# Hybrid block of RWKV, convolution, memory attention, differential attention and gated scans

A Trainium2 kernel in Tile, and a series of changes to it. Each change is traced through the code, then its result is given.

The kernel projects activations, kept as float32r high and low parts, with three matmuls per product, and spills the results to DRAM tiles. In the RWKV phase sixteen units pass through prep, gram and chain generators, while a `Stream` interleaves dense projections and `next_tap` advances a 31-tap depthwise convolution on ScalarE, GpSimd and VectorE. Each layer later runs chunked scans, whose pair matmuls fill `AT` and whose outputs gather in two PSUM banks called `ops`, with stream items issued by `burst`. Tile derives all semaphores from the order of the traced code and gives slots at first writes. Matmuls issued while `pinned` is set keep program order.

## The inputs

The reference program's inputs, by name, type and shape:

~~~text
x: float32 [1, 1024, 1024]
mem: float32 [1, 256, 1024]
g_norm: float32 [1, 1024]
w_in: float32 [1, 1024, 12416]
mu_shift: float32 [1, 3200]
w0: float32 [1, 1024]
w_decay_up: float32 [1, 64, 1024]
a0: float32 [1, 1024]
w_aaa_up: float32 [1, 64, 1024]
k_k: float32 [1, 1024]
k_a: float32 [1, 1024]
r_k: float32 [1, 16, 64]
gn_g: float32 [1, 1024]
gn_b: float32 [1, 1024]
w_proj_rwkv: float32 [1, 1024, 1024]
w_vres_down: float32 [0, 1024, 32]
mu_vres: float32 [0, 32]
v0: float32 [0, 1024]
w_vres_up: float32 [0, 32, 1024]
b_glu: float32 [1, 2048]
w_dw: float32 [1, 31, 1024]
b_dw: float32 [1, 1024]
ln_g: float32 [1, 1024]
ln_b: float32 [1, 1024]
w_proj_conv: float32 [1, 1024, 1024]
b_proj_conv: float32 [1, 1024]
g_mem_norm: float32 [1, 1024]
w_mem_kv: float32 [1, 1024, 2048]
w_proj_mem: float32 [1, 1024, 1024]
w_out: float32 [1, 1024, 1024]
g_final: float32 [1024]
norm_pre_2: float32 [2, 1024]
norm_post_2: float32 [2, 1024]
w_in_2: float32 [2, 1024, 4128]
w_out_2: float32 [2, 1024, 1024]
gla_wa2_fwd_2: float32 [2, 16, 128]
gla_ba_fwd_2: float32 [2, 128]
gla_wa2_bwd_2: float32 [2, 16, 128]
gla_ba_bwd_2: float32 [2, 128]
gla_norm_2: float32 [2, 64]
diff_lq1_2: float32 [2, 64]
diff_lk1_2: float32 [2, 64]
diff_lq2_2: float32 [2, 64]
diff_lk2_2: float32 [2, 64]
diff_norm_2: float32 [2, 128]
hgrn_lb_logits_2: float32 [2, 256]
hgrn_norm_2: float32 [2, 64]
~~~

## The kernel

This version passes the check below. Parts that the changes do not touch are left out, as marked.

~~~python
import math
from collections import deque
from contextlib import ExitStack, nullcontext
import numpy as np
import concourse.bass as bass
import concourse.tile as tile
from concourse import mybir
F32 = mybir.dt.float32
R32 = mybir.dt.float32r
BF16 = mybir.dt.bfloat16
U8 = mybir.dt.uint8
AF = mybir.ActivationFunctionType
ALU = mybir.AluOpType
AX = mybir.AxisListType
PSUM = bass.MemoryType.PSUM
DRAM = bass.MemoryType.DRAM
PREP = 200
KV, MB = 4, 2
STEPS, LEAD, LEAD_IN = 24, 9, 72
FIRST, SKIP, PV = 6, 14, 5
RL, CUT = 2, ((0, 512), (512, 768), (768, 1024))
GT = 11
NEED = 10
LAST = (0, 1, 6, 7, 2, 3, 4, 5)
HEADS = (slice(0, 64), slice(64, 128))
GRAM = (1, 0, 0, 1, 1, 1, 1, 1, 1, 1, 1, 1, 1, 1, 1, 1, 1, 0, 1, 0, 1, 0, 1, 0)
PREP_AT = (9, 11, 13, 15, 17, 19)
KAP = math.exp(-0.5)
_VECS = [("g_norm", 8), ("mu_shift", 25), ("w0", 8), ("a0", 8), ("k_k", 8), ("k_a", 8), ("r_k", 8),
         ("gn_g", 8), ("gn_b", 8), ("b_glu", 16), ("b_dw", 8), ("ln_g", 8), ("ln_b", 8),
         ("b_proj_conv", 8), ("g_mem_norm", 8), ("g_final", 8), ("norm_pre_2", 16), ("norm_post_2", 16)]
VOFF, _o = {}, 0
for _n, _w in _VECS:
    VOFF[_n] = _o
    _o += _w
for _n, _w in [("w_dw", 248), ("gla_ba_f", 2), ("gla_ba_b", 2), ("gla_norm", 2), ("diff_norm", 2),
               ("hgrn_norm", 2), ("lb", 4), ("lq", 2), ("lk", 2)]:
    VOFF[_n] = _o
    _o += _w
NVEC = _o
def _consts():
    C = {}
# ... lines 43 to 57 left out
    C["rst"] = np.tile((t != 0) * 1.0, (128, 8))
    for h in (1, 2, 4, 8, 16, 32):
        C[f"blk{h}"] = ((s[:, None] // (2 * h) == t[None, :] // (2 * h)) & (s[:, None] // h != t[None, :] // h)) * 1.0
    C["eps"] = np.tile(np.array([1e-6, 64e-5, 1e-5, 8 * math.log(2.0), 0, 0, 0, 0]), (128, 1))
    return C
_C = _consts()
_MASKS = np.ascontiguousarray(np.concatenate([_C.pop(f"blk{h}") for h in (1, 2, 4, 8, 16, 32)], axis=1).astype(np.float32))
# ... lines 65 to 68 left out
NCONST = _o
def _rope():
    d = 64
    inv = np.float32(10000.0) ** (-np.arange(0, d, 2, dtype=np.float32) / np.float32(d))
    ang = (np.arange(1024, dtype=np.float32)[None, :] * inv[:, None].astype(np.float32)).astype(np.float64)
    p = np.arange(128) % 64
    fr = p % 16 + 16 * (p // 32)
    sg = np.where(p % 32 < 16, -1.0, 1.0)
    return np.ascontiguousarray(np.stack([np.cos(ang)[fr], sg[:, None] * np.sin(ang)[fr]], 1).astype(np.float32))
def pack(inp):
    f = np.ascontiguousarray
    A = {}
# ... lines 81 to 83 left out
    def ctiles(w):
        n = w.shape[1] // 128
        return f(w.reshape(8, 128, n, 128).transpose(2, 1, 0, 3))
# ... lines 87 to 124 left out
GQ, GK, GV, GG, DQ, DK, DV, DG, HQ, HZF, HZB, HI, HG = 0, 1, 2, 4, 6, 10, 14, 18, 22, 24, 26, 28, 30
class Stream:
    def __init__(self, tc, items):
        self.tc, self.q, self.g = tc, deque(items), None
    def burst(self, n=1):
        while n and (self.g or self.q):
            if self.g is None:
                self.g = self.q.popleft()()
            if self.g is None or next(self.g, True):
                self.g = None
            else:
                n -= 1
    def feed(self, n, late=0):
        with self.tc.high_priority(offset=-late):
            while n > 0 and (self.g or self.q):
                if self.g is None:
                    self.g = self.q.popleft()()
                for _ in self.g or ():
                    pass
                self.g = None
                n -= 1
    def reach(self, left):
        while len(self.q) > left or (len(self.q) == left and self.g):
            self.burst()
class Kern:
    def __init__(self, tc, A, out):
        self.tc, self.nc, self.A, self.out = tc, tc.nc, A, out
        self.pinned, self.one_table, self.wlo_g, self.step = False, None, False, 4
        self.D = {}
    def tpool(self, **kw):
        return self.tc.tile_pool(reuse_waits="tile", **kw)
    def C(self, n):
        o, w = COFF[n]
        return self.const[:, o:o + w]
    def V(self, n, j=0):
        o = VOFF[n] + j
        return self.vecs[:, o:o + 1]
    def act(self, out, in_, func=AF.Copy, **kw):
        with self.tc.issue_after(self.one_table) if self.one_table and func in (AF.Ln, AF.Exp) else nullcontext():
            self.nc.scalar.activation(out=out, in_=in_, func=func, **kw)
    def tt(self, out, a, b, op, eng=None):
        (eng or self.nc.vector).tensor_tensor(out=out, in0=a, in1=b, op=op)
    def mul(self, out, a, b, eng=None):
        self.tt(out, a, b, ALU.mult, eng)
    def stt(self, out, a, s, b, op0, op1):
        self.nc.vector.scalar_tensor_tensor(out=out, in0=a, scalar=s, in1=b, op0=op0, op1=op1)
    def ts(self, out, a, s1, s2, op0=ALU.mult, op1=ALU.add, eng=None):
        (eng or self.nc.vector).tensor_scalar(out=out, in0=a, scalar1=s1, scalar2=s2, op0=op0, op1=op1)
    def lo(self, out, src, hi, eng=None):
        self.tt(out, src, hi.bitcast(F32), ALU.subtract, eng)
    def put(self, o, sl, src, eng=None):
        self.act(o[0][:, sl], src)
        self.lo(o[1][:, sl], src, o[0][:, sl], eng)
    def wtile(self, src, ks=range(8), keep=None):
        wp, r = self.wp, []
        for k in range(0, 8, 4):
# ... lines 181 to 183 left out
            raw = wp.tile([128, 4, 128], F32, tag="wraw", name="wraw", bufs=2)
            self.nc.sync.dma_start(out=raw, in_=src[:, k:k + 4])
            hi, lo = (wp.tile([128, 4, 128], R32, tag=t, name=t) if keep is None else keep(f"{t}{k}") for t in ("whi", "wlo"))
# ... lines 187 to 190 left out
    def mm3(self, ps, w, act, sl, ks=range(8), ends=None):
        first, last = (0, 7) if ends is None else ends
        for k in ks:
            (hi, lo), (ah, al) = w[k], act[k]
            for i, (l, r) in enumerate(((hi, ah), (hi, al), (lo, ah))):
                self.mm(ps, l, r[:, sl], k == first and i == 0, k == last and i == 2)
    def pin(self, ins):
        if self.pinned:
            self.tc.keep_in_program_order(ins)
    def mm(self, out, lhsT, rhs, start=True, stop=True):
        self.pin(self.nc.tensor.matmul(out, lhsT=lhsT, rhs=rhs, start=start, stop=stop))
    def tr(self, out, in_):
        self.pin(self.nc.tensor.transpose(out, in_, self.C("ident")))
    def mm2(self, out, lhsT, rhs, start=True, stop=True):
        for h in HEADS:
            self.mm(out[h], lhsT[h], rhs[h], start, stop)
    def build(self, upto=("rwkv", "comb", "layer0", "out0", "layer1", "out1")):
        nc, tc = self.nc, self.tc
        with ExitStack() as es:
# ... lines 210 to 212 left out
            self.const = self.cp.tile([128, NCONST], F32, name="const")
            nc.sync.dma_start(out=self.const, in_=self.A["consts"])
            self.vecs = self.cp.tile([128, NVEC], F32, name="vecs")
            nc.sync.dma_start(out=self.vecs, in_=self.A["vecs"])
            for n in ("d_rwkv", "d_x", "d_y"):
                setattr(self, n, self.dr.tile([8, 128, 1024], F32, name=n))
# ... lines 219 to 224 left out
            with self.tpool(name="hp", bufs=1) as hp:
                self.hT = [(hp.tile([128, 1024], R32, name=f"hh{k}"), hp.tile([128, 1024], R32, name=f"hl{k}"))
# ... lines 227 to 236 left out
    def start(self, main):
        nc = self.nc
        with (self.tpool(name="nx", bufs=1) as p, self.tpool(name="nxp", bufs=1, space=PSUM) as pp,
# ... lines 240 to 242 left out
            ss = [pp.tile([128, 512], F32, name=f"ss{h}") for h in range(2)]
            xs = []
            for k in range(8):
                x = p.tile([128, 1024], F32, name=f"x{k}")
                nc.sync.dma_start(out=x, in_=self.A["xT"][:, k])
                xs.append(x)
                sq = p.tile([128, 1024], F32, tag="sq", bufs=2, name="sq")
# ... lines 250 to 252 left out
            rs = p.tile([128, 1024], F32, name="rs")
# ... lines 254 to 270 left out
    def derived(self, name, j, n, a, b):
        t, o = self.cp.tile([128, n], F32, name="c_" + name), VOFF[name] + j
        self.ts(t, self.vecs[:, o:o + n], a, b)
        return t
    def eps(self, i):
        o, _ = COFF["eps"]
        return self.const[:, o + i:o + i + 1]
    def spill(self, name):
        if name not in self.D:
            self.D[name] = self.dr.tile([128, 1024], F32, name=name)
        return self.D[name]
    def project(self, wsrc, evac, dst=None, halves=(0, 1)):
        w = self.wtile(wsrc)
        for h in halves:
            sl = slice(h * 512, h * 512 + 512)
            ps = self.fl.tile([128, 512], F32, tag="fl", name="ps")
# ... lines 287 to 294 left out
    def staged(self):
        return self.stg.tile([128, 512], F32, tag="st", name="st")
    def p_shift(self, j, dst=None, out=None):
        mu, om = self.V("mu_shift", j), self.omu[:, j:j + 1]
        last = self.stg.tile([128, 1], F32, tag="last", name="last", bufs=2)
        def evac(h, sl, ps):
            t = self.staged() if out is None else out[:, sl]
            self.act(t, ps, scale=om)
            self.stt(t[:, 1:512], ps[:, 0:511], mu, t[:, 1:512], ALU.mult, ALU.add)
            if h == 0:
                self.act(last, ps[:, 511:512])
            else:
                self.stt(t[:, 0:1], last, mu, t[:, 0:1], ALU.mult, ALU.add)
            return t
        return self.project(self.A["w_in"][j], evac, dst)
    def p_silu(self, w, dst):
        def evac(h, sl, ps):
            t = self.staged()
            self.act(t, ps, AF.Tanh, scale=0.5)
            self.stt(t, t, 1.0, ps, ALU.add, ALU.mult)
            return t
        return self.project(w, evac, dst)
    def p_silu_le(self, w, dst, halves=(0, 1)):
# ... lines 318 to 326 left out
        return self.project(w, evac, dst, halves)
    def p_func(self, w, dst, func=AF.Copy, halves=(0, 1), **kw):
        def evac(h, sl, ps):
            t = self.staged()
            self.act(t, ps, func, **kw)
            return t
        return self.project(w, evac, dst, halves)
    def p_rope(self, w, dst, scale):
        if self.rot is None:
            self.rot = self.rope(self.s1, ("Vst1", "AT1"))
        def evac(h, sl, ps):
            x, sw = self.staged(), self.staged()
            self.act(x, ps, scale=scale)
            self.nc.vector.stream_shuffle(out=sw, in_=x, mask=[(i + 16) % 32 for i in range(32)])
            self.mul(sw, sw, self.rot[1][:, sl], eng=self.nc.gpsimd)
            self.mul(x, x, self.rot[0][:, sl], eng=self.nc.gpsimd)
            self.tt(x, x, sw, ALU.add)
            return x
        return self.project(w, evac, dst)
    def p_glu(self, i, dst):
        ts = []
        def gate(h, sl, ps):
            t = self.staged()
            self.act(t, ps, AF.Tanh, scale=0.5, bias=self.hbg[:, i:i + 1])
            self.ts(t, t, 0.5, 0.5)
            ts.append(t)
        def evac(h, sl, ps):
            self.stt(ts[h], ps, self.V("b_glu", i), ts[h], ALU.add, ALU.mult)
            return ts[h]
        yield from self.project(self.A["w_in"][41 + i], gate)
        yield from self.project(self.A["w_in"][33 + i], evac, dst)
        self.tap_q += [self.taps(i, h) for h in range(2)]
    def rwkv(self):
        nc, tc = self.nc, self.tc
        with ExitStack() as es, ExitStack() as es1:
# ... lines 362 to 371 left out
            self.L2 = p1.tile([128, 8, 64], F32, name="l2")
# ... lines 373 to 381 left out
            for u, U in enumerate(units):
# ... lines 383 to 387 left out
                for s in range(STEPS):
# ... lines 389 to 398 left out
                    self.next_tap()
                    done = left * (u * STEPS + s) // (16 * STEPS)
                    dense.burst(left * (u * STEPS + s + 1) // (16 * STEPS) - done)
                for g in (chain, gram, prep):
                    for _ in g:
                        pass
                self.unit_out(U)
            while self.tap_q:
                self.next_tap()
            self.pinned = False
            while len(dense.q) > 2 or dense.g:
                dense.burst()
            for h in range(2):
                for f in dense.q:
                    for _ in f(halves=(h,)):
                        pass
                for _ in self.unit_post(units[14 + h]):
                    pass
                sl = slice(h * 512, h * 512 + 512)
                for j in range(7):
                    r = p2.tile([128, 512], F32, tag="krv"[j % 3], name="ri")
                    nc.sync.dma_start(out=r, in_=self.d_rwkv[j, :, sl])
                    self.put(self.hT[j], sl, r)
            self.wlo_g, self.step = False, 4
            es1.close()
            with self.tpool(name="cl", bufs=1, side="right") as cl:
                self.conv_ln(cl, self.tp)
    def rwkv_dense(self):
        q, n = [], 0
        main, fill = list(self.rwkv_stream()), deque(self.rwkv_fillers())
        q += main[:LEAD]
        main = main[LEAD:]
        bursts = 8 * (97 - LEAD - 2)
        for u in range(-1, 16):
            new = main[2 * u:2 * u + 2] if 0 <= u < 12 else []
            q += new
            n += 8 * len(new)
            while fill and n < LEAD_IN + (bursts - LEAD_IN) * (u + 1) // 16:
                k, f = fill.popleft()
                q.append(f)
                n += 8 * k
        q += [f for _, f in fill]
        return Stream(self.tc, q), bursts
    def rwkv_fillers(self):
        for i in range(8):
            yield 2, lambda i=i: self.p_glu(i, self.spill(f"u{i}"))
            if i < 4:
                for j in (2 * i, 2 * i + 1):
                    yield 1, lambda j=j: self.p_func(self.A["w_in"][57 + j], self.spill(f"q{j}"), scale=1.0 / 16)
            else:
                for j in (2 * i - 8, 2 * i - 7):
                    yield 1, lambda j=j: self.p_silu(self.A["w_in"][65 + j], self.spill(f"mg{j}"))
        for j in range(8):
            yield 1, lambda j=j: self.p_silu(self.A["w_in"][49 + j], self.spill(f"cg{j}"))
        for b in range(3):
            for j in range(8):
                yield 1, lambda j=8 * b + j, **hs: self.p_func(self.A["w_in"][73 + j], self.spill(f"y{j}"), AF.Tanh, scale=0.5, **hs)
    def next_tap(self):
        while self.tap_q and next(self.tap_q[0], True):
            self.tap_q.popleft()
    def taps(self, i, h):
        nc, p1 = self.nc, self.r1
        u = p1.tile([128, 542], F32, tag="uh", name="uh")
        src = self.D[f"u{i}"]
        if h == 0:
            nc.gpsimd.memset(u[:, 0:30], 0.0)
            nc.sync.dma_start(out=u[:, 30:542], in_=src[:, 0:512])
            self.spill(f"uc{i}")
        else:
            nc.sync.dma_start(out=u, in_=src[:, 482:1024])
        acc = p1.tile([128, 512], F32, tag="uacc", name="uacc")
        self.act(acc, u[:, 0:512], AF.Identity, scale=self.V("w_dw", 31 * i), bias=self.V("b_dw", i))
        acg = p1.tile([128, 512], F32, tag="uacg", name="acg")
        for j in range(31 - GT, 31):
            t = acg if j == 31 - GT else p1.tile([128, 512], F32, tag="ut", name="ut")
            self.ts(t, u[:, j:j + 512], self.V("w_dw", 31 * i + j), None, ALU.mult, ALU.bypass, eng=nc.gpsimd)
            if t is not acg:
                self.tt(acg, acg, t, ALU.add, eng=nc.gpsimd)
        for j in range(1, 31 - GT):
            self.stt(acc, u[:, j:j + 512], self.V("w_dw", 31 * i + j), acc, ALU.mult, ALU.add)
            yield False
        self.tt(acc, acc, acg, ALU.add)
        nc.sync.dma_start(out=self.D[f"uc{i}"][:, h * 512:h * 512 + 512], in_=acc)
    def rwkv_stream(self):
        yield lambda: self.p_shift(24, self.spill("lora"))
        for pr in range(8):
            for n, j in (("k", 8), ("r", 0), ("v", 16)):
                yield lambda n=n, j=j, pr=pr: self.p_shift(j + pr, self.spill(f"{n}{pr}"))
            yield lambda pr=pr: self.p_silu(self.A["w_in"][25 + pr], self.spill(f"g{pr}"))
    def lead_in(self, units):
        yield from self.unit_prep(units[0])
# ... lines 490 to 498 left out
    def unit_prep(self, U):
# ... lines 500 to 502 left out
        f32 = lambda tag, pool=p1: pool.tile([128, 512], F32, tag=tag, name=tag)
        ch = lambda t: t.rearrange("p (n c) -> p n c", c=64)
        def load(tag, src, pool=p2):
            t = f32(tag, pool)
            nc.sync.dma_start(out=t, in_=src[:, sl])
            return t
# ... lines 509 to 511 left out
        wup = p2.tile([128, 256], F32, tag="wup", name="wup")
        nc.sync.dma_start(out=wup, in_=self.A["w_up"][:, pr * 256:pr * 256 + 256])
        zps = mmp.tile([128, 512], F32, tag="mm", name="zps")
# ... lines 515 to 519 left out
        aps = mmp.tile([128, 512], F32, tag="mm", name="aps")
# ... lines 521 to 527 left out
        E1 = p1.tile([128, 8, 65], F32, tag="E1", name="E1")
        ecm = p2.tile([128, 8], F32, tag="ecm", name="ecm")
# ... lines 530 to 539 left out
        gN = p2.tile([128, 8], F32, tag="gN", name="gN")
# ... lines 541 to 545 left out
        nps = mmp.tile([128, 512], F32, tag="mm", name="nps")
# ... lines 547 to 556 left out
    def unit_prep_end(self, U):
# ... lines 558 to 560 left out
        for q in range(2):
            qs = slice(4 * q, 4 * q + 4)
            AR = self.r4.tile([128, 4, 128], F32, tag="AR", name="AR")
# ... lines 564 to 576 left out
        bps = self.mmp.tile([128, 512], F32, tag="mm", name="bps")
        self.mm(bps, self.C("bones"), pb)
        yield
        bv = self.r3.tile([128, 512], F32, tag="bv", name="bv")
# ... lines 581 to 583 left out
    def unit_gram(self, U):
# ... lines 585 to 587 left out
        f32 = lambda tag, pool=p1: pool.tile([128, 512], F32, tag=tag, name=tag)
        ch = lambda t: t.rearrange("p (n c) -> p n c", c=64)
        q4 = lambda tag, pool, w=64: pool.tile([128, 4, w], F32, tag=tag, name=tag)
        psum = lambda: tp.tile([128, 512], F32, tag="t", name="tps")
        NM = p1.tile([128, 8, 2, 64], F32, tag="NM", name="NM")
        mask = lambda n: self.C(n).rearrange("p (o u c) -> p o u c", o=1, u=1).to_broadcast([128, 2, 2, 64])
        YV = f32("YV", p2)
# ... lines 595 to 600 left out
        Vst = p1.tile([128, 8, 64], F32, tag="Vst", name="Vst")
# ... lines 602 to 604 left out
        def grams(q, i):
            AR, n = U["AR"][q], 4 * q + i
            if i == 0:
                BK = p2.tile([128, 2, 4, 64], F32, tag="BK", name="BK")
# ... lines 609 to 611 left out
                MMs.append(p4.tile([128, 4, 2, 64], F32, tag="M", name="MM"))
            BK, MM = BKs[q], MMs[q]
            g = self.gp.tile([128, 2, 4, 64], F32, tag="g", name="g")
# ... lines 615 to 619 left out
        def turned(q):
            bk = p4.tile([128, 2, 4, 64], F32, tag="bT", name="bk")
# ... lines 622 to 665 left out
        N16 = p1.tile([128, 8, 16], F32, tag="N16", name="N16")
        nc.vector.tensor_reduce(out=N16, in_=n16.rearrange("p (n b t) -> p n t b", b=4, t=16), axis=AX.X, op=ALU.add)
        T16 = p1.tile([128, 8, 16], F32, tag="T16", name="T16")
        nc.vector.tensor_copy(out=T16, in_=self.C("i16").rearrange("p (o c) -> p o c", o=1).to_broadcast([128, 8, 16]))
        for s in range(15):
            w = 15 - s
            B = p2.tile([128, 8, 16], F32, tag="B", name="B")
            nc.vector.stream_shuffle(out=B[:, :, 0:w], in_=N16[:, :, s + 1:16], mask=[s] * 16 + [16 + s] * 16)
            tm = p1.tile([128, 8, 16], F32, tag="tm", name="tm")
# ... lines 675 to 684 left out
        t8 = lambda tag, pool=p1: pool.tile([128, 8, 64], F32, tag=tag, name=tag)
# ... lines 686 to 690 left out
        for lv in range(2):
# ... lines 692 to 702 left out
            TT = t8("TT", p2) if lv else T8
# ... lines 704 to 706 left out
    def unit_chain(self, U, S):
        p2, p3 = self.r2, self.r3
        gN = U["gN"]
        yps = U["y"] = self.yp.tile([128, 512], F32, tag="y", name="yps")
        if S is not None:
            S1 = p3.tile([128, 64], F32, tag="S", name="S1")
            self.act(S1, S, scale=U["ecm"][:, 0:1])
            S = S1
        for n in range(8):
            q, i = divmod(n, 4)
            AR, X, gKV = U["AR"][q][:, i], U["X"][q][:, i], U["KV"][q][:, i]
            if n % 2 == 0:
                c2 = self.chp.tile([128, 2, 256], F32, tag="ch", name="ch")
            c1 = c2[:, n % 2]
            ysl = yps[:, n * 64:n * 64 + 64]
            Z = X
            first = S is None
            if not first:
                self.mm2(c1[:, 0:64], AR[:, 0:64], S)
                Z = p2.tile([128, 64], F32, tag="Z", name="Z")
                self.tt(Z, c1[:, 0:64], X, ALU.add)
                gS = p2.tile([128, 64], F32, tag="gS", name="gS")
# ... lines 729 to 732 left out
            SA = p2.tile([128, 64], F32, tag="SA", name="SA")
# ... lines 734 to 736 left out
            Sn = p3.tile([128, 64], F32, tag="S", name="S")
            self.stt(Sn, c1[:, 128:192], gN[:, n:n + 1], gKV if first else gS, ALU.mult, ALU.add)
            self.mm2(ysl, SA, U["M"][q][:, i], first, True)
            S = U["S"] = Sn
            yield
    def unit_out(self, U):
        U["ys"] = self.rp.tile([128, 512], F32, tag="ys", name="ys", bufs=2)
        self.tt(U["ys"], U["y"], U["YV"], ALU.add)
    def unit_post(self, U):
        pr, sl, bv, ys = U["pr"], U["sl"], U["bv"], U["ys"]
        f32 = lambda tag, pool: pool.tile([128, 512], F32, tag=tag, name=tag)
        sq = f32("xc", self.rp)
        self.act(sq, ys, AF.Square)
        vps = self.mmp.tile([128, 512], F32, tag="mm", name="vps2")
# ... lines 751 to 764 left out
    def halves(self):
        return [(h, slice(h * 512, h * 512 + 512)) for h in range(2)]
    def split_in(self, src, o, sl):
        r = self.staged()
        self.nc.sync.dma_start(out=r, in_=src[:, sl])
        self.put(o, sl, r)
    def branch_tile(self, pool, b, j, O, wproj, last, ks=range(8)):
# ... lines 772 to 779 left out
        for h, sl in self.halves():
            t = pool.tile([128, 512], F32, tag="gt", name="gt")
            nc.sync.dma_start(out=t, in_=self.D[f"y{8 * b + j}"][:, sl])
            if prev:
                y = pool.tile([128, 512], F32, tag="yt", name="yt")
                nc.sync.dma_start(out=y, in_=ydst[:, sl])
            ps = self.fl.tile([128, 512], F32, tag="fl", name="ps")
# ... lines 787 to 803 left out
    def branch(self, *args):
        for _ in self.branch_tile(*args):
            pass
    def combine(self):
        nc, tc = self.nc, self.tc
        with ExitStack() as es:
            ob = es.enter_context(self.tpool(name="ob", bufs=1, side="right"))
            self.fl = es.enter_context(self.tpool(name="bfl", bufs=2, space=PSUM))
            OB = [(ob.tile([128, 1024], R32, name=f"oh{j}"), ob.tile([128, 1024], R32, name=f"ol{j}")) for j in range(8)]
# ... lines 813 to 815 left out
                def conv_in():
                    for h, sl in self.halves():
                        for j in range(8):
                            self.split_in(self.D[f"uc{j}"], OB[j], sl)
# ... lines 820 to 826 left out
            with (self.tpool(name="bt", bufs=1) as bt, self.tpool(name="b5", bufs=2) as b5,
                  self.tpool(name="bst", bufs=2, space=PSUM) as sp):
                T = [bt.tile([128, 1024], F32, name=f"t{j}") for j in range(8)]
                self.boundary(b5, sp, self.A["w_out"], OB, T, None)
    def mem_norm(self, pr, p, pp):
        nc = self.nc
        mh, ml = (pr.tile([128, 8, 256], R32, name=n) for n in ("mh", "ml"))
        xm = p.tile([128, 8, 256], F32, name="xm")
        nc.sync.dma_start(out=xm, in_=self.A["memT"])
        ss = pp.tile([128, 512], F32, tag="mt", name="ss")
        sq = p.tile([128, 8, 256], F32, name="msq")
# ... lines 838 to 840 left out
        rs = p.tile([128, 256], F32, name="mrs")
# ... lines 842 to 848 left out
    def mem_kv(self, i, mT, pp):
        j, v = divmod(i, 2)
        hd, e = divmod(j, 2)
        for n, shape in (f"mk{j}", [128, 256]), (f"mv{hd}", [128, 2, 256]):
            if n not in self.D:
                self.D[n] = self.dr.tile(shape, F32, name=n)
        w = self.wtile(self.A["w_mem_kv"][8 * v + j])
        ps = pp.tile([128, 512], F32, tag="mp", name="ps")
# ... lines 857 to 861 left out
        if v:
            tp = pp.tile([128, 512], F32, tag="mt", name="tp")
# ... lines 864 to 872 left out
    def mem(self, pool, O, burst, start):
# ... lines 874 to 876 left out
        def head(hd):
            kT, vm = [], p2.tile([128, 2, 2, 256], R32, tag="vm", name="vm")
            for e in range(2):
                r = self.staged()[:, 0:256]
                nc.sync.dma_start(out=r, in_=self.D[f"mk{2 * hd + e}"])
                kh, kl = (p1.tile([128, 256], R32, tag=t_, name=t_) for t_ in (f"kh{e}", f"kl{e}"))
# ... lines 883 to 890 left out
        def queries(hd, sl):
            q = []
            for e in range(2):
                qh, ql = (p2.tile([128, 512], R32, tag=f"{t_}{e}", name=t_) for t_ in ("qh", "ql"))
                r = self.staged()
                nc.sync.dma_start(out=r, in_=self.D[f"q{2 * hd + e}"][:, sl])
                self.act(qh, r)
                self.lo(ql, r, qh)
                q.append((qh, ql))
            return q
        def scores(q, kT, ts_):
            sc = scp.tile([128, 256], F32, tag="sc", name="sc")
# ... lines 903 to 908 left out
            nm = p2.tile([128, 4], F32, tag="nm", name="nm")
            nc.vector.reduce_max(out=nm[:, 0:1], in_=sc, axis=AX.X, negate=True)
            P = p2.tile([128, 256], F32, tag="P", name="P")
            self.act(P, sc, AF.Exp, bias=nm[:, 0:1], accum_out=nm[:, 1:2])
            nc.vector.reciprocal(out=nm[:, 2:3], in_=nm[:, 1:2])
            dg = p2.tile([128, 128], F32, tag="dg", name="dg")
            self.mul(dg, self.C("ident"), nm[:, 2:3].to_broadcast([128, 128]), eng=nc.gpsimd)
            return P, dg
        def turn(P, dg, pt, ts_):
            for m in range(2):
                self.mm(pt[m][:, ts_], P[:, m * 128:m * 128 + 128], dg)
        def split(pt):
            PT = []
            for m in range(2):
                ph, pl = (p2.tile([128, 512], R32, tag=t_, name=t_) for t_ in ("ph", "pl"))
                self.act(ph, pt[m])
                self.lo(pl, pt[m], ph)
                PT.append((ph, pl))
            return PT
        def values(hd, sl, vm, PT):
            for e in range(2):
                t = self.staged()
                nc.sync.dma_start(out=t, in_=self.D[f"mg{2 * hd + e}"][:, sl])
                ap = mmp.tile([128, 512], F32, tag="mm", name="ap")
# ... lines 933 to 942 left out
        for i in range(32 + 3):
            if i < 32:
# ... lines 945 to 948 left out
                if tt == 0:
                    q = queries(hd, sl)
                    pt = [ptp.tile([128, 512], F32, tag="pt", name="pt") for _ in range(2)]
# ... lines 952 to 964 left out
    def conv_ln(self, cl, sp):
        nc = self.nc
        hg, hb = self.hln[:, 0:8], self.hln[:, 8:16]
        f32 = lambda tag, **kw: cl.tile([128, 512], F32, tag=tag, name=tag, **kw)
        for h, sl in self.halves():
            U, acc = [], f32("acc")
            for j in range(8):
                r = f32(f"u{j}")
                nc.sync.dma_start(out=r, in_=self.D[f"uc{j}"][:, sl])
                U.append(r)
                if j:
                    self.tt(acc, U[0] if j == 1 else acc, r, ALU.add, eng=nc.gpsimd)
            st = sp.tile([128, 512], F32, tag="t", name="st")
            self.mm(st, self.C("ones"), acc)
            mean = f32("mean")
            self.act(mean, st, scale=1.0 / 1024)
            acc = f32("acc")
            for j in range(8):
                self.tt(U[j], U[j], mean, ALU.subtract)
                sq = acc if j == 0 else f32("sq", bufs=2)
                self.act(sq, U[j], AF.Square)
                if j:
                    self.tt(acc, acc, sq, ALU.add, eng=nc.gpsimd)
            st = sp.tile([128, 512], F32, tag="t", name="st")
            self.mm(st, self.C("ones"), acc)
            rs = mean
            self.act(rs, st, AF.Ln, scale=1.0 / 1024, bias=self.eps(2))
            self.act(rs, rs, AF.Exp, scale=-0.5)
            for j in range(8):
                r = U[j]
                self.mul(r, r, rs)
                t = f32("sq", bufs=2)
                self.act(t, r, AF.Tanh, scale=hg[:, j:j + 1], bias=hb[:, j:j + 1])
                self.act(r, r, AF.Identity, scale=hg[:, j:j + 1], bias=hb[:, j:j + 1])
                self.stt(r, t, 1.0, r, ALU.add, ALU.mult)
                g = f32("g", bufs=2)
                nc.sync.dma_start(out=g, in_=self.D[f"cg{j}"][:, sl])
                self.stt(r, r, 0.5, g, ALU.mult, ALU.mult)
                nc.sync.dma_start(out=self.D[f"uc{j}"][:, sl], in_=r)
    def boundary(self, p2, sp, wout, Y, T, l, wk=None):
# ... lines 1005 to 1010 left out
        for t0, t1 in ((0, 512), (512, 1024)) if l != 1 else CUT:
            sl = slice(t0, t1)
            tile_ = lambda tag, **kw: p2.tile([128, 512], F32, tag=tag, name=tag, **kw)[:, 0:t1 - t0]
            acc = [tile_(f"acc{i}", bufs=1) for i in range(2 if l is None else 1)]
            for j in range(8):
                w = kept.get(j) or self.wtile(wout[j], keep=None if wk is None or j < (2 if l else 2) else
                                              lambda t: wk.tile([128, 4, 128], R32, name=f"{t}{j}"))
                if wk is not None and j >= (2 if l else 2):
                    kept[j] = w
                ps = self.fl.tile([128, 512], F32, tag="fl", name="ps")[:, 0:t1 - t0]
# ... lines 1021 to 1038 left out
            def rstd(a, name, scale=None):
                st = sp.tile([128, 512], F32, tag="st", name="st")[:, 0:t1 - t0]
# ... lines 1041 to 1078 left out
    def layer_out(self, l):
        with ExitStack() as es:
            pool = lambda n, b, **kw: es.enter_context(self.tpool(name=n, bufs=b, **kw))
            self.logexp()
            p1, p2 = pool("e1", 1), pool("e2", 2)
            self.fl, sp = pool("efl", 2, space=PSUM), pool("est", 2, space=PSUM)
            T = [p1.tile([128, 1024], F32, name=f"t{j}") for j in range(8)]
            self.boundary(p2, sp, self.A["w_out_2"][l], self.hT, T, l, pool("ew", 1))
    def layer_stream(self, l):
        W = self.A["w_in_2"][l]
        P = lambda j, n, **kw: lambda **hs: self.p_func(W[j], self.spill(f"{n}_{l}"), **kw, **hs)
        S = lambda j, n: lambda **hs: self.p_silu_le(W[j], self.spill(f"{n}_{l}"), **hs)
# ... lines 1091 to 1104 left out
    def load(self, pool, name, sl=slice(0, 1024), tag=None):
        t = pool.tile([128, sl.stop - sl.start], F32, tag=tag or name, name="ld")
        self.nc.sync.dma_start(out=t, in_=self.D[name][:, sl])
        return t
# ... lines 1109 to 1122 left out
    def held(self, i, dt=F32):
        return self.hq.tile([128, 1024], dt, tag=f"h{i}", name=f"h{i}")
    def finish_head(self, p, psum, tag, o, ones, inv, nw, gate, sl):
        r = p.tile([128, 512], F32, tag="fr", name="fr", bufs=2)
        self.act(r, o, AF.Square)
        st = psum.tile([128, 512], F32, tag=tag, name="fst")
# ... lines 1129 to 1134 left out
    def logexp(self):
        if self.one_table:
            return
        ld = self.tc.keep_in_program_order(self.nc.scalar.preload_act_table_set("natural_log_exp_and_others"))
        self.one_table = ld.ins
    def diff_load(self, n, l, sl):
        t = self.staged()
        self.nc.sync.dma_start(out=t, in_=self.D[f"d{n}_{l}"][:, sl])
        return t
# ... lines 1144 to 1159 left out
    def diff_v(self, hd, l, psum, tag):
        vt = self.held(5).rearrange("p (n c) -> p n c", n=8)
        for h, sl in self.halves():
            x = self.diff_load(f"{hd}v", l, sl)
            tp = psum.tile([128, 512], F32, tag=tag, name="tp")
            for i in range(4):
                self.tr(tp[:, i * 128:i * 128 + 128], x[:, i * 128:i * 128 + 128])
            self.act(vt[:, 4 * h:4 * h + 4], tp.rearrange("p (n c) -> p n c", n=4))
        return vt
    def rope(self, pool, tags):
        r = [pool.tile([128, 1024], F32, tag=t, name="rope") for t in tags]
        for i in range(2):
            self.nc.sync.dma_start(out=r[i], in_=self.A["rope"][:, i])
        return r
    def diff(self, l):
        nc, tc = self.nc, self.tc
        li = 0.8 - 0.6 * math.exp(-0.3 * l)
        with ExitStack() as es:
# ... lines 1178 to 1180 left out
            lt = p1.tile([128, 8], F32, name="lt")
# ... lines 1182 to 1184 left out
            lps = opp.tile([128, 512], F32, tag="op", name="lps")
# ... lines 1186 to 1189 left out
            nw = p1.tile([128, 1], F32, name="nw")
            self.ts(nw, self.V("diff_norm", l), 1.0 - li, 0.0)
            Qz = [[p1.tile([128, 128], R32, name=f"qz{s}{c}") for c in range(2)] for s in range(2)]
# ... lines 1193 to 1196 left out
            def weights(Qs, Kd, kl, t0, D):
                P = []
# ... lines 1199 to 1201 left out
                for c in range(2):
                    sc = scp.tile([128, 1024], F32, tag="sc", name="sc")
# ... lines 1204 to 1208 left out
                    p = p3.tile([128, 1024], F32, tag="p", name="p")
# ... lines 1210 to 1215 left out
            def attend(hd, ops, half):
                (Qs, Kd, kl), vt = ops
                sl = slice(half * 512, half * 512 + 512)
                o_ps = opp.tile([128, 4, 128], F32, tag="op", name="o_ps")
                D = p2.tile([128, 4, 8], F32, tag="D", name="D")
                for tt in range(4):
                    p = weights(Qs, Kd, kl, half * 512 + tt * 128, D[:, tt])
                    wT = p2.tile([128, 8, 128], F32, tag="wT", name="wT")
                    for hb in range(2):
                        wt = wtp.tile([128, 512], F32, tag="wt", name="wt")
# ... lines 1226 to 1231 left out
                o = p2.tile([128, 4, 128], F32, tag="os", name="os")
                r = p2.tile([128, 8], F32, tag="or", name="or")
# ... lines 1234 to 1239 left out
                tp = wtp.tile([128, 512], F32, tag="wt", name="otp")
# ... lines 1241 to 1255 left out
    def p_ga(self, l, halves=(0, 1)):
        wh, wl = (self.wp.tile([128, 4, 128], R32, tag=t, name=t).rearrange("p a b -> p (a b)")[:, 0:256].rearrange(
            "p (k c) -> p k c", k=8) for t in ("whi", "wlo"))
        raw = self.wp.tile([128, 4, 128], F32, tag="wraw", name="wraw", bufs=2).rearrange("p a b -> p (a b)")
# ... lines 1260 to 1267 left out
        for h in halves:
            sl = slice(h * 512, h * 512 + 512)
            ps = self.fl.tile([128, 512], F32, tag="fl", name="ps")
# ... lines 1271 to 1276 left out
            for d in range(2):
                zp = self.fl.tile([128, 512], F32, tag="fl", name="zp")
                self.mm(zp, wa2[0:32, 128 * d:128 * d + 128], ga[0:32])
                x = self.staged()
                self.act(x, zp, AF.Identity, bias=self.V("gla_ba_b" if d else "gla_ba_f", l))
                self.nc.sync.dma_start(out=dst[d][:, sl], in_=x)
            yield
    def scans(self, l, stream):
        nc, tc = self.nc, self.tc
        with ExitStack() as es:
# ... lines 1287 to 1291 left out
            self.msk = p1.tile([128, 384], U8, name="msk")
            m = self.staged()[:, 0:384]
            nc.sync.dma_start(out=m, in_=self.A["masks"])
            nc.vector.tensor_copy(out=self.msk, in_=m)
            self.zz = p1.tile([1, 128], BF16, name="zz")
            nc.vector.memset(self.zz, 0.0)
            lb = self.lower_bounds(p1) if l else None
            count = iter(range(1000))
            def burst():
                if next(count) % SKIP:
                    stream.burst()
            self.rot = None
            left = len(stream.q)
            self.value_rows(stream, l)
            nxt = self.scan_prep(0, l, lb)
            stream.feed(PV)
            self.pinned = True
            for i in range(3):
                cur = nxt
                self.scan_levels(cur, burst)
                if i == 0:
                    stream.reach(left)
# ... lines 1314 to 1322 left out
    def value_rows(self, stream, l):
        nc = self.nc
        w = []
        for k in range(8):
            raw = self.wp.tile([128, 4, 128], F32, tag="wraw", name="wraw", bufs=2).rearrange("p a b -> p (a b)")
            nc.sync.dma_start(out=raw, in_=self.A["w_v2"][l, :, k])
            if k % 2 == 0:
                hi, lo = ((self.held(k, R32), self.held(k + 1, R32)) if k < 4 else
                          (self.s2.tile([128, 1024], R32, tag=t, name="vw") for t in ("u", "KT")))
# ... lines 1332 to 1335 left out
        rows = [self.dr.tile([128, 512], F32, name=f"sv{n}_{l}") for n in range(8)]
        self.D[f"sv_{l}"] = rows
        def tile(n):
            ts_ = slice(n * 128, n * 128 + 128)
            ps = self.fl.tile([128, 512], F32, tag="fl", name="ps")
            for k in range(8):
                (hi, lo), (ah, al) = w[k], self.hT[k]
                for i, (a, b) in enumerate(((ah, hi), (al, hi), (ah, lo))):
                    self.mm(ps, a[:, ts_], b, k == 0 and i == 0, k == 7 and i == 2)
                if k == 3:
                    yield
            t = self.staged()
            self.act(t, ps)
            nc.sync.dma_start(out=rows[n], in_=t)
            yield
        stream.q.extendleft([lambda n=n: tile(n) for n in reversed(range(8))])
    def ln1p(self, z):
        e = self.s1.tile([128, 1024], F32, tag="e", name="e")
        self.act(e, z, AF.Abs)
        self.act(e, e, AF.Exp, scale=-1.0)
        self.act(e, e, AF.Ln, bias=self.C("ones")[:, 0:1])
        return e
    def scan_prep(self, i, l, lb):
        nc = self.nc
        G = 1 if i else 2
        dk = 64 // G
        def ld(n, j):
            t = self.held(j)
            nc.sync.dma_start(out=t, in_=self.D[f"s{i}{n}_{l}"])
            return t
        I = dict(i=i, G=G, cells=[(slice(64 * e + g * dk, 64 * e + g * dk + dk), e, g) for g in range(G) for e in range(2)])
# ... lines 1367 to 1386 left out
    def lower_bounds(self, p1):
        o = VOFF["lb"]
        l0, l1 = self.vecs[:, o:o + 2], self.vecs[:, o + 2:o + 4]
        t = p1.tile([128, 8], F32, name="lbt")
        r = p1.tile([128, 4], F32, name="lb")
        m, e0, e1, s = (t[:, 2 * i:2 * i + 2] for i in range(4))
        self.tt(m, l0, l1, ALU.max)
        self.tt(e0, l0, m, ALU.subtract)
        self.tt(e1, l1, m, ALU.subtract)
        self.act(t[:, 2:6], t[:, 2:6], AF.Exp)
        self.tt(s, e0, e1, ALU.add)
        self.nc.vector.reciprocal(out=s, in_=s)
        self.mul(e0, e0, s)
        self.mul(e1, e1, s)
        self.tt(r[:, 0:2], e0, e1, ALU.add)
        self.tt(r[:, 0:2], r[:, 0:2], e0, ALU.subtract)
        self.ts(r[:, 2:4], r[:, 0:2], -1.0, 1.0)
        return r
    def quads(self, j0=0, j1=8):
        for j in range(j0, j1):
            for x, e in ((0, 0), (1, 1), (0, 1), (1, 0)):
                yield j, 2 * j + x, x, e
    def scan_levels(self, I, burst):
        nc = self.nc
        p1, p2 = self.s1, self.s2
        G, cells, q, (kf, kb), (gf, gb) = I["G"], I["cells"], I["q"], I["k"], I["g"]
        T = lambda tag, pool: pool.tile([128, 1024], F32, tag=tag, name=tag)
        AT = [T(f"AT{g}", p1) for g in range(G)]
        def pairs(KK, QQ, li):
            for g in range(G):
                aps = [self.qa.tile([128, 512], F32, tag="a", name="aps") for _ in range(2)]
                for j0 in (0, 4):
                    for j, n, x, e in self.quads(j0, j0 + 4):
                        ns, r = slice(n * 64, n * 64 + 64), cells[2 * g + e][0]
                        self.mm(aps[e][HEADS[x], j * 64:j * 64 + 64], KK[r, ns], QQ[r, ns])
                    burst()
                for e in range(2):
                    dst = AT[g][:, e * 512:e * 512 + 512]
                    if li == 0:
                        self.act(dst, aps[e])
                    else:
                        m = self.msk[:, 64 * (li - 1):64 * li].rearrange("p (o c) -> p o c", o=1).to_broadcast([128, 8, 64])
                        nc.vector.copy_predicated(out=c8(dst), mask=m, data=c8(aps[e]))
        KK = T("kk", self.s3)
        self.tt(KK, kf, kb, ALU.add)
        pairs(KK, q, 0)
        tots = [gf, gb]
        for li, hh in enumerate((1, 2, 4, 8, 16, 32)):
# ... lines 1435 to 1437 left out
            for d in range(2):
                t2 = tots[d].rearrange("p (b x) -> p b x", x=2)
                t = p1.tile([128, 512 if li % 2 == 0 else 256], F32, tag=f"tot{d}{li % 2}", name="tot")[:, 0:nb]
                self.mul(t, t2[:, :, 0], t2[:, :, 1])
                nt.append(t)
            KK, QQ = T("kk", self.s3), self.held(5)
            self.act(vw(KK)[:, :, 0], vw(kf)[:, :, 0])
            self.act(vw(KK)[:, :, 1], vw(kb)[:, :, 1])
            if hh == 1:
                self.mul(vw(QQ)[:, :, 0], vw(gb)[:, :, 0], vw(q)[:, :, 0])
# ... lines 1448 to 1460 left out
    def scan_out(self, I, l, nw, burst):
# ... lines 1462 to 1464 left out
        Vst = [p1.tile([128, 8, 128], F32, tag=f"Vst{g}", name="Vst") for g in range(G)]
# ... lines 1466 to 1470 left out
        for d in range(2):
            k = I["k"][d]
            ust = p2.tile([128, 64, 16], F32, tag="u", name="ust")
            KT = []
            for hb in range(2):
                kt = p2.tile([128, 4, 128], F32, tag="KT", name="KT")
                tp = self.qt.tile([128, 512], F32, tag="t", name="tp")
# ... lines 1478 to 1483 left out
            up = [self.qt.tile([128, 512], F32, tag="t", name="up") for _ in range(2)]
# ... lines 1485 to 1492 left out
            df = p1.tile([128, 64, 16], F32, tag="e", name="df")
            dec = I["tots"][d].rearrange("p (o n) -> p o n", o=1)
            self.act(df, (dec if d == 0 else dec[:, :, ::-1]).to_broadcast([128, 64, 16]))
            nc.vector.memset(df[:, :, 0:1], 0.0)
            fl = lambda t: t.rearrange("p v n -> p (v n)")
            nc.vector.tensor_tensor_scan(out=fl(ust), data0=fl(df), data1=fl(ust), initial=0.0, op0=ALU.mult, op1=ALU.add)
            S = self.s3.tile([128, 16, 64], F32, tag="kk", name="S")
            self.act(S, ust.rearrange("p v n -> p n v"))
            sb.append(S)
        y0 = I["i"] + 5 if I["i"] else 0
        last = lambda: None
        for g in range(G):
            for hb in range(2):
                ops = [self.qo.tile([128, 512], F32, tag="o", name="ops") for _ in range(2)]
                for t in ops:
                    self.mm(t, self.zz, self.const[0:1, 0:256].bitcast(BF16), True, False)
                for j, n, x, e in self.quads(4 * hb, 4 * hb + 4):
                    r, h = cells[2 * g + e][0], HEADS[x]
                    o = [t[HEADS[e], n % 8 * 64:n % 8 * 64 + 64] for t in ops]
                    ns, c = slice(n * 64, n * 64 + 64), 512 * e + 64 * j
                    last_ = j % 4 == 3 and x != e
                    if n > 0:
                        self.mm(o[e], sb[0][r, n - 1], Q[0][r, ns], False, last_ and n == 15)
                    if n < 15:
                        self.mm(o[e], sb[1][r, 14 - n], Q[1][r, ns], False, last_)
                    self.mm(o[x], Vst[g][h, j, HEADS[e]], AT[g][h, c:c + 64], False, last_)
                o = p2.tile([128, 512], F32, tag="os", name="os")
                self.act(o, ops[0])
                self.tt(o, o, ops[1], ALU.add)
                burst()
                last()
                sl = slice(hb * 512, hb * 512 + 512)
                def last(o=o, j=y0 + g, sl=sl):
                    self.finish_head(p1, self.qt, "t", o, self.C("bones"), 1.0 / 64, nw, f"g{j}_{l}", sl)
                    nc.sync.dma_start(out=self.d_y[j, :, sl], in_=o)
        burst()
        last()
def c8(t):
    return t.rearrange("p (n c) -> p n c", c=64)
def kernel(**inputs):
    import concourse.bacc as _bacc
    from concourse.bass_utils import run_bass_kernel_spmd as _run
    nc = _bacc.Bacc("TRN2", target_bir_lowering=False, num_devices=1)
    packed = pack({n: np.asarray(a) for n, a in inputs.items()})
    arrays, aps = {}, {}
    for name, a in packed.items():
        arrays[f"in_{name}_dram"] = a
        aps[name] = nc.dram_tensor(f"in_{name}_dram", a.shape, mybir.dt.from_np(a.dtype), kind="ExternalInput").ap()
    out = nc.dram_tensor("out_0_dram", (8, 128, 1024), F32, kind="ExternalOutput").ap()
# ... lines 1542 to 1547 left out
~~~

## The check

Each version is built for the chip and then run in the instruction-level simulator with its race detector on. The run must end, and the outputs must be finite and agree with the reference within bounds. A version can fail by a data race (a PSUM bank conflict among them), a semaphore race, a deadlock, NaN or inf, wrong values, a read of memory that it has not written, or a refusal by the build. The simulator fills memory that was never written with NaN and refuses most reads of bytes that still belong to an earlier tile. Tile gives a tile its slot at its first write; tiles of one tag take their slots in the order in which the code first writes them, while other ready work may be reordered; a deadlock over slots is found when the kernel is built.

## Change 1, to the kernel above

~~~diff
--- before.py
+++ after.py
@@ -19,7 +19,7 @@
 STEPS, LEAD, LEAD_IN = 24, 9, 72
 FIRST, SKIP, PV = 6, 14, 5
 RL, CUT = 2, ((0, 512), (512, 768), (768, 1024))
-GT = 11
+GT = 16
 NEED = 10
 LAST = (0, 1, 6, 7, 2, 3, 4, 5)
 HEADS = (slice(0, 64), slice(64, 128))
@@ -396,7 +396,8 @@
                         next(post, None)
                     if s in PREP_AT:
                         next(prep, None)
-                    self.next_tap()
+                    if (u * STEPS + s) % 3:
+                        self.next_tap()
                     done = left * (u * STEPS + s) // (16 * STEPS)
                     dense.burst(left * (u * STEPS + s + 1) // (16 * STEPS) - done)
                 for g in (chain, gram, prep):
@@ -466,17 +467,20 @@
             self.spill(f"uc{i}")
         else:
             nc.sync.dma_start(out=u, in_=src[:, 482:1024])
-        acc = p1.tile([128, 512], F32, tag="uacc", name="uacc")
-        self.act(acc, u[:, 0:512], AF.Identity, scale=self.V("w_dw", 31 * i), bias=self.V("b_dw", i))
-        acg = p1.tile([128, 512], F32, tag="uacg", name="acg")
-        for j in range(31 - GT, 31):
-            t = acg if j == 31 - GT else p1.tile([128, 512], F32, tag="ut", name="ut")
-            self.ts(t, u[:, j:j + 512], self.V("w_dw", 31 * i + j), None, ALU.mult, ALU.bypass, eng=nc.gpsimd)
-            if t is not acg:
+        keep = self.tc.keep_in_program_order
+        w = lambda j: self.V("w_dw", 31 * i + j)
+        acc, acg = (p1.tile([128, 512], F32, tag=t, name=t) for t in ("uacc", "uacg"))
+        keep(nc.scalar.activation(out=acc, in_=u[:, 0:512], func=AF.Identity, scale=w(0), bias=self.V("b_dw", i)))
+        for k in range(GT):
+            j = 31 - GT + k
+            t = acg if k == 0 else p1.tile([128, 512], F32, tag="ut", name="ut", bufs=2)
+            keep(nc.scalar.activation(out=t, in_=u[:, j:j + 512], func=AF.Copy, scale=w(j)))
+            if k:
                 self.tt(acg, acg, t, ALU.add, eng=nc.gpsimd)
-        for j in range(1, 31 - GT):
-            self.stt(acc, u[:, j:j + 512], self.V("w_dw", 31 * i + j), acc, ALU.mult, ALU.add)
-            yield False
+            if 1 <= k <= 30 - GT:
+                keep(nc.vector.scalar_tensor_tensor(out=acc, in0=u[:, k:k + 512], scalar=w(k), in1=acc, op0=ALU.mult, op1=ALU.add))
+            if k:
+                yield False
         self.tt(acc, acc, acg, ALU.add)
         nc.sync.dma_start(out=self.D[f"uc{i}"][:, h * 512:h * 512 + 512], in_=acc)
     def rwkv_stream(self):
~~~

The change sets GT to 16, skips next_tap on every third step, and makes taps compute its Pool-side products on ScalarE, interleaved with VectorE steps and kept in program order. Two things are to be checked: whether every tap from 0 to 30 enters acc or acg exactly once, and whether the kept ScalarE and VectorE order can always obtain slots of uh, ut, uacc and uacg.

With GT = 16, `acc` starts from tap 0 on ScalarE. The loop runs k = 0 to 15, so `j = 31 - GT + k` runs from 15 to 30. The product for k = 0 is acg itself, and every other one is a ut that GpSimd adds to acg. The VectorE step needs `1 <= k <= 30 - GT`, that is k = 1 to 14, all inside range(16), and it uses tap k. The count is 1 + 14 + 16 = 31 taps, each once, and the closing `self.tt(acc, acc, acg, ALU.add)` joins the two sums.

`next_tap` advances only `self.tap_q[0]` and pops it when it ends, so one generator is open at a time. The last readers of u stand in its loop, that of acg is the closing add, and that of acc is the closing `dma_start`. All come before the next generator's first writes of these tags. With `bufs=2`, a ut waits for the GpSimd add that reads the ut two before it. Each kept instruction waits only for code in front of it, so no circle over slots can form.

Verdict: it passes the check.

Result: the version passed the check.

## Change 2, to the kernel above

~~~diff
--- before.py
+++ after.py
@@ -19,7 +19,7 @@
 STEPS, LEAD, LEAD_IN = 24, 9, 72
 FIRST, SKIP, PV = 6, 14, 5
 RL, CUT = 2, ((0, 512), (512, 768), (768, 1024))
-GT = 11
+GT = 16
 NEED = 10
 LAST = (0, 1, 6, 7, 2, 3, 4, 5)
 HEADS = (slice(0, 64), slice(64, 128))
@@ -396,7 +396,8 @@
                         next(post, None)
                     if s in PREP_AT:
                         next(prep, None)
-                    self.next_tap()
+                    if (u * STEPS + s) % 3:
+                        self.next_tap()
                     done = left * (u * STEPS + s) // (16 * STEPS)
                     dense.burst(left * (u * STEPS + s + 1) // (16 * STEPS) - done)
                 for g in (chain, gram, prep):
~~~

The change raises GT from 11 to 16, giving GpSimd more of the taps, and calls next_tap on two of every three steps. Two things are to be checked: whether the ut, uacg, uacc and uh slots are always released for the next first write at the new split and pace, and whether every uc{i} is written before conv_ln reads it.

The first step of a taps generator writes acc on ScalarE, then runs j = 15 to 30 on GpSimd: j = 15 writes acg, and each later product fills a ut whose only reader is the add on the next line. VectorE then takes j = 1 to 14 with a yield after each. The last reader of u is in these loops, that of acg is the closing `self.tt`, and that of acc is the closing `dma_start`. `next_tap` advances only `self.tap_q[0]` and pops it at its end, so all of these precede the next generator's first writes. At any pace a slot wait points to earlier code.

Of 384 steps, 256 have a nonzero remainder by 3. Sixteen generators with 14 yields need a little over 224 advances, and `while self.tap_q:` issues whatever is left after the units. By the weights in `rwkv_dense`, the last `p_glu` ends within 8 * (24 + 30) = 432 of 688 bursts, so all sixteen are queued by then. `conv_ln` is called later, and Tile orders its loads behind the stores to the same `uc{i}` tiles.

Verdict: it passes the check.

Result: the version passed the check.

## Change 3, on top of change 1

~~~diff
--- before.py
+++ after.py
@@ -396,8 +396,7 @@
                         next(post, None)
                     if s in PREP_AT:
                         next(prep, None)
-                    if (u * STEPS + s) % 3:
-                        self.next_tap()
+                    self.next_tap()
                     done = left * (u * STEPS + s) // (16 * STEPS)
                     dense.burst(left * (u * STEPS + s + 1) // (16 * STEPS) - done)
                 for g in (chain, gram, prep):
~~~

The change calls next_tap on every step again, while taps keeps its ScalarE products and its kept program order. Two things are to be checked: whether the kept instructions of taps can always proceed at this pace given the slots of uh, ut, uacc and uacg, and whether each load of u follows the p_glu stores of u{i} that it reads.

A taps generator has 15 yields, so sixteen of them take a little over 240 of the 384 calls. When `tap_q` is empty, `while self.tap_q and next(...)` returns at once. Only `self.tap_q[0]` advances, and the next generator opens after the earlier one has issued its closing add and `dma_start`. Inside one generator, the ut of product k, from k = 3 on, needs the slot of product k - 2, whose reader, the GpSimd add, stands two iterations earlier. The next uh, uacc and uacg and the first two ut need tiles whose last accessors are all in the finished generator. The kept ScalarE and VectorE instructions therefore wait only on code already in front of them, at one call per step too.

`p_glu` runs both projections through `yield from`, the second with `dst`, and only then executes `self.tap_q += ...`. The stores of both halves of `u{i}` are thus traced before either load, including the load of columns 482 to 1023. The DMA page of the Trainium skill says that only the completion semaphore orders a read after a write. Tile supplies that wait, since store and load name the same DRAM tile.

Verdict: it passes the check.

Result: the version passed the check.

## Change 4, to the kernel above

~~~diff
--- before.py
+++ after.py
@@ -19,7 +19,7 @@
 STEPS, LEAD, LEAD_IN = 24, 9, 72
 FIRST, SKIP, PV = 6, 14, 5
 RL, CUT = 2, ((0, 512), (512, 768), (768, 1024))
-GT = 11
+GT = 16
 NEED = 10
 LAST = (0, 1, 6, 7, 2, 3, 4, 5)
 HEADS = (slice(0, 64), slice(64, 128))
~~~

The change raises GT from 11 to 16, so that taps gives sixteen products to GpSimd and fourteen steps to VectorE, with next_tap still called on every step. Two things are to be checked: whether the two ranges in taps still cover each tap once, and whether the slots of ut, uacg, uacc and uh are always released for the next first write.

With GT = 16, `range(31 - GT, 31)` is 15 to 30: sixteen GpSimd products. `range(1, 31 - GT)` is 1 to 14: fourteen VectorE steps. Tap 0 is the scale of the ScalarE write that begins acc. The ranges meet at 14 and 15, so 1 + 14 + 16 = 31 taps enter once each. The widest slice, `u[:, 30:542]`, ends at the last of the 542 columns of u.

All GpSimd work of a generator is issued before its first yield. j = 15 writes acg directly; each later ut is read by the add on the following line, before the next ut is written. A generator has 14 yields, so the sixteen take a little over 224 of 384 calls of `next_tap`, which touches only `self.tap_q[0]`. The next generator's u, acc, acg and ut are first written after the finished one has issued its last VectorE step, its closing add and its store. Each slot is thus held by a tile whose accessors all stand earlier in the code, and each wait ends.

Verdict: it passes the check.

Result: the version passed the check.

## Change 5, on top of change 1

~~~diff
--- before.py
+++ after.py
@@ -19,7 +19,7 @@
 STEPS, LEAD, LEAD_IN = 24, 9, 72
 FIRST, SKIP, PV = 6, 14, 5
 RL, CUT = 2, ((0, 512), (512, 768), (768, 1024))
-GT = 16
+GT = 11
 NEED = 10
 LAST = (0, 1, 6, 7, 2, 3, 4, 5)
 HEADS = (slice(0, 64), slice(64, 128))
~~~

The change sets GT back to 11 while keeping the rewritten taps, whose single loop over k issues both the acg products and the acc steps. Two things are to be checked: whether the kept order still leaves the ut, uacc and uacg slots obtainable, and whether range(GT) together with the test on 30 - GT applies every tap from 0 to 30 exactly once.

One generator is open at a time, because `next_tap` advances `self.tap_q[0]` alone. With GT = 11 it issues k = 0 to 10, ten of these with a ut. Each ut is read by the GpSimd add in its own iteration, and the two buffers let ScalarE run one product ahead. The closing add and the closing `dma_start` are the last readers of acg and acc, in front of the next generator's first writes. The kept instructions wait only for earlier code, so the slots come free.

`j = 31 - GT + k` now runs from 20 to 30, so acg holds eleven taps. The VectorE step is allowed for `1 <= k <= 30 - GT`, that is up to k = 19, but `range(GT)` ends at k = 10. acc receives tap 0 and taps 1 to 10. Taps 11 to 19, nine of the 31, enter neither sum. Every tile is written and every sum is finite, so nothing stops the run: each `uc{i}` is stored without those nine products, and `conv_ln` normalizes a wrong convolution that flows into the output.

Verdict: it gives wrong values.

Result: the version gave wrong values.

~~~text
output 0 (1, 1024, 1024): relative error 5.714e-01 (under 2e-2 is asked for); farthest at (0, 94, 900): 7.705605983734131 for -29.715068817138672
~~~
